# Grouping of the adaLN column-strip matmuls into PE scheduling steps of per-tensor size

A Trainium2 kernel in Tile, reviewed for correctness before it was run.

## The reference

~~~python
import jax, jax.numpy as jnp
from jax import lax
import numpy as np
D_MODEL = 1024
BATCH = 1
SEQ = 1024
DEPTH = 1
GRID_W = 64
CTX_LEN = 256
N_MIXERS = 2
N_A_LAYERS = (DEPTH + N_MIXERS - 1) // N_MIXERS
N_B_LAYERS = DEPTH // N_MIXERS
POOL_WINDOWS = (2, 4, 8, 16)
POOL_GROUPS = 4
POOL_GROUP_DIM = D_MODEL // POOL_GROUPS
NA_HEADS = 16
NA_HEAD_DIM = D_MODEL // NA_HEADS
WIN_H = 8
WIN_W = 16
COL_BAND = 2 * WIN_W
D_FF = 2816
CONV_W = 3
ADA_CHUNKS = 6
EPS = 1e-6
NEG_INF = -1e30
kernel_name = 'hybrid_pool_natten_dit_block'
def rms_norm(x, g):
    x32 = x.astype(jnp.float32)
    y = x32 * lax.rsqrt(jnp.mean(x32 * x32, axis=-1, keepdims=True) + EPS)
    return (y * g.astype(jnp.float32)).astype(x.dtype)
def modulate(h, shift, scale):
    return h * (1 + scale) + shift
def ada_mods(cond, w, b):
    mods = (jax.nn.silu(cond) @ w + b)[..., None, :]
    return jnp.split(mods, ADA_CHUNKS, axis=-1)
def centred_window_mean(u, w):
    n = u.shape[1]
    u32 = u.astype(jnp.float32)
    cs = jnp.concatenate([jnp.zeros_like(u32[:, :1]), jnp.cumsum(u32, axis=1)], axis=1)
    t = jnp.arange(n)
    lo = jnp.maximum(t - w // 2, 0)
    hi = jnp.minimum(t + w // 2, n)
    cnt = (hi - lo).astype(jnp.float32)
    return ((cs[:, hi] - cs[:, lo]) / cnt[None, :, None]).astype(u.dtype)
def pool_mixer(u, w_groups, scale):
    outs = []
    for g, win in enumerate(POOL_WINDOWS):
        ug = u[..., g * POOL_GROUP_DIM:(g + 1) * POOL_GROUP_DIM]
        outs.append((centred_window_mean(ug, win) - ug) @ w_groups[g])
    return jnp.concatenate(outs, axis=-1) * scale
def depthwise_conv(h, w, b):
    n = h.shape[1]
    p = CONV_W // 2
    hp = jnp.pad(h, ((0, 0), (p, p), (0, 0)))
    out = b
    for j in range(CONV_W):
        out = out + hp[:, j:j + n] * w[j]
    return out
def conv_ffn(u, w_up, conv_w, conv_b, w_down):
    h = depthwise_conv(u @ w_up, conv_w, conv_b)
    gate, val = jnp.split(h, 2, axis=-1)
    return (jax.nn.gelu(gate) * val) @ w_down
def column_band_tables():
    n_cb = GRID_W // WIN_W
    qcol = np.arange(GRID_W).reshape(n_cb, WIN_W)
    band_start = np.clip(np.arange(n_cb) * WIN_W - WIN_W // 2, 0, GRID_W - COL_BAND)
    band = band_start[:, None] + np.arange(COL_BAND)[None]
    win_start = np.clip(qcol - WIN_W // 2, 0, GRID_W - WIN_W)
    kc = band[:, None, :]
    valid = (kc >= win_start[..., None]) & (kc < win_start[..., None] + WIN_W)
    dc = np.clip(kc - qcol[..., None] + WIN_W - 1, 0, 2 * WIN_W - 2)
    return band, valid, dc
def split_heads(t, n_parts):
    bsz, n, _ = t.shape
    t = t.reshape(bsz, n, n_parts, NA_HEADS, NA_HEAD_DIM)
    return [jnp.transpose(t[:, :, j], (0, 2, 1, 3)) for j in range(n_parts)]
def context_self_attention(uc, w_qkv, w_o):
    bsz, m, _ = uc.shape
    q_c, k_c, v_c = split_heads(uc @ w_qkv, 3)
    s = jnp.einsum('bhqd,bhkd->bhqk', q_c, k_c).astype(jnp.float32) * (NA_HEAD_DIM ** -0.5)
    p = jax.nn.softmax(s, axis=-1).astype(v_c.dtype)
    o = jnp.einsum('bhqk,bhkd->bhqd', p, v_c)
    return jnp.transpose(o, (0, 2, 1, 3)).reshape(bsz, m, D_MODEL) @ w_o
def neighbourhood_attention(u, uc, w_qkv, w_o, rpb):
    bsz, n, _ = u.shape
    rows = n // GRID_W
    kh = min(WIN_H, rows)
    n_cb = GRID_W // WIN_W
    nk = kh * COL_BAND
    scale = NA_HEAD_DIM ** -0.5
    band, valid, dc = column_band_tables()
    band_idx = jnp.asarray(band)
    col_valid = jnp.asarray(valid)
    dc_idx = jnp.asarray(dc)
    q, k, v = [t.reshape(bsz, NA_HEADS, rows, GRID_W, NA_HEAD_DIM) for t in split_heads(u @ w_qkv, 3)]
    k_c, v_c = split_heads(uc @ w_qkv[:, D_MODEL:], 2)
    def row_block(r):
        s0 = jnp.clip(r - kh // 2, 0, rows - kh)
        q_r = lax.dynamic_index_in_dim(q, r, axis=2, keepdims=False)
        q_r = q_r.reshape(bsz, NA_HEADS, n_cb, WIN_W, NA_HEAD_DIM)
        def gather_band(t):
            t_r = lax.dynamic_slice_in_dim(t, s0, kh, axis=2)
            t_b = t_r[:, :, :, band_idx]
            return jnp.moveaxis(t_b, 3, 2).reshape(bsz, NA_HEADS, n_cb, nk, NA_HEAD_DIM)
        k_b, v_b = gather_band(k), gather_band(v)
        dr_idx = s0 + jnp.arange(kh) - r + WIN_H - 1
        bias = rpb[:, dr_idx[:, None, None, None], dc_idx[None]]
        bias = jnp.where(col_valid[None, None], bias.astype(jnp.float32), NEG_INF)
        bias = jnp.moveaxis(bias, 1, 3).reshape(NA_HEADS, n_cb, WIN_W, nk)
        s_lat = jnp.einsum('bhnqd,bhnkd->bhnqk', q_r, k_b).astype(jnp.float32) * scale + bias
        s_ctx = jnp.einsum('bhnqd,bhcd->bhnqc', q_r, k_c).astype(jnp.float32) * scale
        p = jax.nn.softmax(jnp.concatenate([s_lat, s_ctx], axis=-1), axis=-1).astype(v.dtype)
        o = (jnp.einsum('bhnqk,bhnkd->bhnqd', p[..., :nk], v_b)
             + jnp.einsum('bhnqc,bhcd->bhnqd', p[..., nk:], v_c))
        return o.reshape(bsz, NA_HEADS, GRID_W, NA_HEAD_DIM)
    o = lax.map(row_block, jnp.arange(rows))
    return jnp.transpose(o, (1, 0, 3, 2, 4)).reshape(bsz, n, D_MODEL) @ w_o
def setup_inputs(seed: int = 0) -> dict:
    key = jax.random.key(seed)
    ks = jax.random.split(key, 19)
    D = D_MODEL
    G = POOL_GROUP_DIM
    def nrm(k, shape, s):
        return jax.random.normal(k, shape, jnp.float32) * s
    return {
        'x': nrm(ks[0], (BATCH, SEQ, D), 1.0),
        'c': nrm(ks[1], (BATCH, D), 1.0),
        'ctx': nrm(ks[2], (BATCH, CTX_LEN, D), 1.0),
        'c_ctx': nrm(ks[3], (D,), 1.0),
        'ada_w': nrm(ks[4], (DEPTH, D, ADA_CHUNKS * D), 0.5 * D ** -0.5),
        'ada_b': nrm(ks[5], (DEPTH, ADA_CHUNKS * D), 0.02),
        'mix_pre_g': 1.0 + nrm(ks[6], (DEPTH, D), 0.05),
        'mix_post_g': 1.0 + nrm(ks[7], (DEPTH, D), 0.05),
        'ffn_pre_g': 1.0 + nrm(ks[8], (DEPTH, D), 0.05),
        'ffn_post_g': 1.0 + nrm(ks[9], (DEPTH, D), 0.05),
        'pool_w': nrm(ks[10], (N_A_LAYERS, POOL_GROUPS, G, G), G ** -0.5),
        'pool_scale': 1.0 + nrm(ks[11], (N_A_LAYERS, D), 0.1),
        'na_w_qkv': nrm(ks[12], (N_B_LAYERS, D, 3 * D), D ** -0.5),
        'na_w_o': nrm(ks[13], (N_B_LAYERS, D, D), D ** -0.5),
        'na_rpb': nrm(ks[14], (N_B_LAYERS, NA_HEADS, 2 * WIN_H - 1, 2 * WIN_W - 1), 0.5),
        'ffn_w_up': nrm(ks[15], (DEPTH, D, 2 * D_FF), D ** -0.5),
        'ffn_conv_w': nrm(ks[16], (DEPTH, CONV_W, 2 * D_FF), CONV_W ** -0.5),
        'ffn_conv_b': nrm(ks[17], (DEPTH, 2 * D_FF), 0.02),
        'ffn_w_down': nrm(ks[18], (DEPTH, D_FF, D), D_FF ** -0.5),
    }
def reference(x, c, ctx, c_ctx, ada_w, ada_b, mix_pre_g, mix_post_g, ffn_pre_g, ffn_post_g,
              pool_w, pool_scale, na_w_qkv, na_w_o, na_rpb,
              ffn_w_up, ffn_conv_w, ffn_conv_b, ffn_w_down):
    for i in range(DEPTH):
        last = i == DEPTH - 1
        j = i // N_MIXERS
        sh1, sc1, g1, sh2, sc2, g2 = ada_mods(c, ada_w[i], ada_b[i])
        csh1, csc1, cg1, csh2, csc2, cg2 = ada_mods(c_ctx, ada_w[i], ada_b[i])
        u = modulate(rms_norm(x, mix_pre_g[i]), sh1, sc1)
        if i % N_MIXERS == 0:
            y = pool_mixer(u, pool_w[j], pool_scale[j])
            if not last:
                uc = modulate(rms_norm(ctx, mix_pre_g[i]), csh1, csc1)
                yc = pool_mixer(uc, pool_w[j], pool_scale[j])
        else:
            uc = modulate(rms_norm(ctx, mix_pre_g[i]), csh1, csc1)
            y = neighbourhood_attention(u, uc, na_w_qkv[j], na_w_o[j], na_rpb[j])
            if not last:
                yc = context_self_attention(uc, na_w_qkv[j], na_w_o[j])
        x = x + g1 * rms_norm(y, mix_post_g[i])
        if not last:
            ctx = ctx + cg1 * rms_norm(yc, mix_post_g[i])
        f = conv_ffn(modulate(rms_norm(x, ffn_pre_g[i]), sh2, sc2),
                     ffn_w_up[i], ffn_conv_w[i], ffn_conv_b[i], ffn_w_down[i])
        x = x + g2 * rms_norm(f, ffn_post_g[i])
        if not last:
            fc = conv_ffn(modulate(rms_norm(ctx, ffn_pre_g[i]), csh2, csc2),
                          ffn_w_up[i], ffn_conv_w[i], ffn_conv_b[i], ffn_w_down[i])
            ctx = ctx + cg2 * rms_norm(fc, ffn_post_g[i])
    return x
_drawn_inputs = setup_inputs
def setup_inputs(seed=0):
    import zlib
    import numpy as np
    out = dict(_drawn_inputs(seed))
    spreads = {}
    factors = {'mix_pre_g': 3.61,
     'mix_post_g': 3.759,
     'ffn_pre_g': 3.001,
     'ffn_post_g': 3.77,
     'ffn_conv_b': 7.456}
    for name, (base, spread) in spreads.items():
        noise = np.random.default_rng([zlib.crc32(name.encode()), seed]).standard_normal(out[name].shape)
        drawn = base * np.exp(spread * noise) if base else spread * noise
        out[name] = __import__('jax').numpy.asarray(drawn.astype(out[name].dtype))
    for name, factor in factors.items():
        out[name] = (out[name] * factor).astype(out[name].dtype)
    return out
~~~

## The kernel before

This version passed the check below.

Parts that the change does not touch are left out, as marked.

~~~python
import heapq
from contextlib import ExitStack
import concourse.bass as bass
import concourse.tile as tile
from concourse import mybir
from concourse.masks import make_identity
from concourse._compat import with_exitstack
F32 = mybir.dt.float32
F32R = mybir.dt.float32r
AF = mybir.ActivationFunctionType
ALU = mybir.AluOpType
PSUM = bass.MemoryType.PSUM
DRAM = bass.MemoryType.DRAM
P = 128
D = 1024
T = 1024
H = 512
NK = D // P
NT = T // P
FF = 2816
NF = FF // P
NH = NF // 2
G = 4
BW = 144
ED = 8
EPS = 1e-6
NPAGE = 50
NBANK = 8
NPLAIN = 1
TUNE = {
    "yorder": (1, 3, 4, 2, 5, 6, 0, 7),
    "spare1": 8,
    "spare2": 8,
    "strips": ("sh1",),
    "LA": 8,
    "OA": 6,
    "x1rank": 1000,
    "dma":
        "x.1 x.0 x.2 x.3 x.4 x.5 x.6 x.7 sc1.0 sc1.1 sc1.2 sc1.3 sc1.4 sc1.5 sc1.6 sc1.7 ab pw.1 pw.0 gr g1.0 "
        "g1row g1.1 g1.2 g1.3 g1.4 g1.5 g1.6 g1.7 a2.0.0.0 a2.1.0.0 a2.0.0.1 a2.1.0.1 a2.0.0.2 a2.1.0.2 "
        "a2.0.0.3 a2.1.0.3 sh1.0 sh1.1 sh1.2 w.0 w.22 sh1.3 sh1.4 sh1.5 sh1.6 sh1.7 cv a2.0.1.0 a2.1.1.0 "
        "a2.0.1.1 a2.1.1.1 a2.0.1.2 a2.1.1.2 a2.0.1.3 a2.1.1.3 w.1 w.23 w.24 w.2 w.3 w.25",
    "early": 0,
    "quarters": ((0, 0), (1, 0), (0, 1), (1, 1)),
}
BIAS = {"y4": 4, "tl0": 6, "a2m0": -2, "a2f0": 2, "g1q": -15, "edge": -30, "pool": -30, "tr01": -8, "z6": 8, "y1": 4, "tr11": -30, "upa0": 15, "conv": 8, "m1": 8}
class Schedule:
    def __init__(self, room):
        self.room = dict(room)
        self.ops, self.kind, self.hist, self.uses = [], {}, {}, {}
        self.cls = ""
    def tile(self, kind, *names):
        for n in names:
            self.kind[n] = kind
    def op(self, eng, fn, r="", w="", after=(), rank=None, spare=0):
        i = len(self.ops)
        eng = [eng] if isinstance(eng[0], str) else list(eng)
        deps, names = set(after), set()
        for keys, wr in ((r, False), (w, True)):
            for k in keys.split():
                n, _, part = k.partition(":")
                names.add(n)
                h = self.hist.setdefault(n, {})
                if part not in h:
                    h[part] = [None, []]
                for q, (lw, rd) in h.items():
                    if q == part or not q or not part:
                        if lw is not None:
                            deps.add(lw)
                        if wr:
                            deps.update(rd)
                if wr:
                    for q in h:
                        if q == part or not part:
                            h[q] = [i, []]
                else:
                    h[part][1].append(i)
        deps.discard(i)
        for n in names:
            self.uses[n] = self.uses.get(n, 0) + 1
        self.ops.append(dict(eng=eng, fn=fn, deps=deps, names=names, rank=rank, spare=spare, bias=BIAS.get(self.cls, 0.0)))
        return i
    def lag(self, a, b):
        return {"D": 0.9}.get(a, 0.2) if a != b else 0.0
    def order(self):
        n = len(self.ops)
        succ = [[] for _ in range(n)]
        for i, o in enumerate(self.ops):
            for d in o["deps"]:
                succ[d].append(i)
        tail = [0.0] * n
        for i in range(n - 1, -1, -1):
            o = self.ops[i]
            e = o["eng"][0][0]
            tail[i] = o["eng"][0][1] + max([tail[s] + self.lag(e, self.ops[s]["eng"][0][0]) for s in succ[i]], default=0.0)
            o["prio"] = tail[i] + o["bias"] if o["rank"] is None else o["rank"]
        left = [len(o["deps"]) for o in self.ops]
        ready_t = [0.0] * n
        free, uses, held = dict(self.room), dict(self.uses), set()
        engines = {e for o in self.ops for e, _ in o["eng"]}
        busy = dict.fromkeys(engines, 0.0)
        cand = {e: set() for e in engines}
        waiting, ends, out = [], [], []
        def open_(i):
            heapq.heappush(waiting, (ready_t[i], i))
        for i in range(n):
            if not left[i]:
                open_(i)
        now, done = 0.0, 0
        while done < n:
            while waiting and waiting[0][0] <= now + 1e-9:
                _, i = heapq.heappop(waiting)
                for e, _ in self.ops[i]["eng"]:
                    cand[e].add(i)
            while ends and ends[0][0] <= now + 1e-9:
                _, i = heapq.heappop(ends)
                done += 1
                for m in self.ops[i]["names"]:
                    uses[m] -= 1
                    if not uses[m] and m in self.kind:
                        free[self.kind[m]] += 1
            moved = True
            while moved:
                moved = False
                for e in sorted(engines):
                    if busy[e] > now + 1e-9 or not cand[e]:
                        continue
                    for i in sorted(cand[e], key=lambda i: (-self.ops[i]["prio"], i)):
                        o = self.ops[i]
                        dur = dict(o["eng"])[e]
                        e0, d0 = o["eng"][0]
                        if e != e0:
                            ahead = sum(self.ops[q]["eng"][0][1] for q in cand[e0]
                                        if self.ops[q]["eng"][0][0] == e0 and self.ops[q]["prio"] > o["prio"])
                            if max(busy[e0], now) + ahead + d0 <= now + dur:
                                continue
                        new = [m for m in o["names"] if m in self.kind and m not in held]
                        need = {}
                        for m in new:
                            need[self.kind[m]] = need.get(self.kind[m], 0) + 1
                        if any(free[k] < c + o["spare"] for k, c in need.items()):
                            continue
                        for k, c in need.items():
                            free[k] -= c
                        held.update(new)
                        for x, _ in o["eng"]:
                            cand[x].discard(i)
                        busy[e] = now + dur
                        heapq.heappush(ends, (now + dur, i))
                        out.append((now, len(out), i, e))
                        for s in succ[i]:
                            ready_t[s] = max(ready_t[s], now + dur + self.lag(e, self.ops[s]["eng"][0][0]))
                            left[s] -= 1
                            if not left[s]:
                                open_(s)
                        moved = True
                        break
            nxt = [t for t in busy.values() if t > now + 1e-9]
# ... lines 159 to 162 left out
            if not nxt and done < n:
                stuck = [(e, len(c)) for e, c in cand.items()]
                raise RuntimeError(f"schedule stuck at {now} {stuck} {free} {done}/{n} {sorted(m for m in held if uses[m])}")
            now = min(nxt, default=now)
# ... lines 167 to 171 left out
def pool_ffn_block(ctx, tc, x, c_cols, ada, ada2, ada_bc, ada_br, gains_c, gains_r, pool_w,
                   band, band_e, w_up, conv, w_down, out):
    nc = tc.nc
    V, A, PL, PE = nc.vector, nc.scalar, nc.gpsimd, nc.tensor
    ADD, SUB, MUL = ALU.add, ALU.subtract, ALU.mult
    const = ctx.enter_context(tc.tile_pool(name="const", bufs=1))
    pages = ctx.enter_context(tc.tile_pool(name="pages", bufs=1))
    psum = ctx.enter_context(tc.tile_pool(name="psum", bufs=NBANK, space=PSUM))
    dram = ctx.enter_context(tc.tile_pool(name="dram", bufs=1, space=DRAM))
    ctx.enter_context(tc.manual_schedule())
    S = Schedule({"page": NPAGE, "bank": NBANK})
    op = S.op
    tiles = {}
    def t(name):
        if name not in tiles:
            n = name.replace("~", "_").replace(".", "_")
            if S.kind[name] == "page":
                tiles[name] = pages.tile([P, 1024], F32R if name[-1] == "~" else F32, name=n, tag="page", bufs=NPAGE)
            else:
                tiles[name] = psum.tile([P, H], F32, name=n, tag="ps")
        return tiles[name]
    def lo_(name, h):
        return t(name)[:, h * H:(h + 1) * H]
    def pg(*names):
        S.tile("page", *names)
    def bk(*names):
        S.tile("bank", *names)
    def cst(name, shape):
        return const.tile(shape, F32, name=name, tag=name)
# ... lines 201 to 222 left out
    def pool1(n, k=1):
        return ("P", k * (0.06 + 1.1e-3 * n))
    def pe(us):
        return ("E", us)
    order = [0]
    def load(ap, name, spare=0, fixed=False, part=None, after=(), r="", us=1.32):
# ... lines 229 to 232 left out
        def fn(e):
            o = t(name) if part is None else lo_(name, part)
            e.dma_start(out=o, in_=ap)
        w = name if part is None else f"{name}:{part}"
# ... lines 237 to 239 left out
    ident, ones = cst("ident", [P, P]), cst("ones", [P, P])
    eps, scx, sel = cst("eps", [P, 1]), cst("scx", [P, NK, 32]), cst("sel", [P, 4])
    sc, th = cst("sc", [P, NK]), cst("th", [P, NK])
    z, zs = cst("z", [P, 2, G, ED]), cst("zs", [P, 2, NK, ED])
    a1, sh1 = cst("a1", [P, NK]), cst("sh1", [P, NK])
    a2 = [cst(f"a2_{h}", [P, 4]) for h in range(2)]
    sh2 = [cst(f"sh2_{h}", [P, 4]) for h in range(2)]
    pg("psr")
# ... lines 248 to 264 left out
    A.activation(th, cc, AF.Tanh, scale=0.5)
    A.activation(cst("root", [P, 1]), eps, AF.Sqrt)
    V.tensor_scalar(th, th, 0.5, 0.5, MUL, ADD)
    V.tensor_tensor(sc, th, cc, MUL)
    V.tensor_copy(scx, sc[:, :, None].to_broadcast([P, NK, 32]))
    PF = [f for i in range(NPLAIN) for f in (i, NF + i)]
    def wload(f, **kw):
        pg(f"w.{f}")
        load(w_up[f].rearrange("p k f -> p (k f)"), f"w.{f}", **kw)
    def small_load(o, ap, w, us):
        order[0] += 1
        op(("D", us), lambda e: e.dma_start(out=o() if callable(o) else o, in_=ap), "", w, rank=1e6 - order[0])
    pg("g1")
    op(("P", 0.9), lambda e: e.memset(t("g1"), 0.0), "", "g1")
    chunk = {"sc1": 1, "g1": 2, "sh1": 0}
    for item in TUNE["dma"].split():
        n, *k = item.split(".")
        k = [int(v) for v in k]
        sp = dict(fixed=True, spare=TUNE["spare2" if n in ("a2", "w") else "spare1"] if n != "x" else 0)
        if n == "x":
            pg(item)
            load(x[k[0] * P:(k[0] + 1) * P], item, **sp)
        elif n in chunk:
            pg(item)
            load(ada[chunk[n], :, k[0], :], item, **sp)
        elif n == "a2":
            pg(item)
            load(ada2[k[0], k[1], :, k[2]], item, **sp)
        elif n == "w":
            wload(k[0], **sp)
        elif n == "pw":
            pg(item)
            load(pool_w[:, k[0]], item, **sp)
        elif n == "gr":
            pg("grb")
            small_load(lambda: t("grb"), gains_r[1:2].partition_broadcast(P), "grb", 1.4)
        elif n == "g1row":
            small_load(lambda: t("g1")[0:1, :], ada_br[0:1], "g1", 0.1)
        elif n == "ab":
            small_load(abc, ada_bc, "abc", 0.1)
            small_load(gc, gains_c, "gc", 0.1)
        else:
            small_load(cv, conv, "cv", 0.3)
    stat = {}
    def squares(key, srcs, names, junk, bank):
        ms = stat["m" + key] = cst("ms" + key, [P, len(srcs)])
        for i, (src, n) in enumerate(zip(srcs, names)):
            def fn(e, i=i, src=src):
                s = src()
                w = s.shape[-1]
                e.activation(t(junk)[:, i * w:i * w + w], s, AF.Square, scale=1.0 / 32.0, accum_out=ms[:, i:i + 1])
            op(("A", 0.57 if bank else 0.2 + 0.83e-3 * 1024 / len(srcs)), fn, n,
               f"m{key}:{i} {junk}:{i}" if len(srcs) > 1 else f"m{key}:{i} {junk}")
    def rstd(key, n):
        r = stat["r" + key] = cst("rs" + key, [P, 1])
        ms = stat["m" + key]
        def fn(e):
            e.activation(r, ms[:, n - 1:n], AF.Sqrt, bias=ms[:, n - 2:n - 1] if n > 1 else eps)
        for k in range(n - 1):
            op(("A", 0.25), lambda e, k=k: e.activation(ms[:, k:k + 1], ms[:, k:k + 1], AF.Identity,
                                                        bias=ms[:, k - 1:k] if k else eps),
               f"m{key}:{k - 1}" if k else "", f"m{key}:{k}")
        op(("A", 0.25), fn, f"m{key}:{n - 2} m{key}:{n - 1}" if n > 1 else f"m{key}", f"q{key}")
        op(("V", 0.2), lambda e: e.reciprocal(r, r), f"q{key}", f"r{key}")
    def bcast(name, key, dst):
        pg(dst)
        for h in range(2):
            b = f"rb.{key}.{h}"
            bk(b)
            op(pe(1.9), lambda e, b=b, h=h: e.matmul(t(b), ones[0:1, :], t(name)[0:1, h * H:(h + 1) * H], start=True, stop=True),
               name, b, rank=1e6)
            op(("V", 0.6), lambda e, b=b, h=h: e.tensor_copy(lo_(dst, h), t(b)), b, f"{dst}:{h}")
    def macs(key, n, first=True):
        acc = f"{key}" if not first else f"{key}.acc"
        if first:
            pg(acc)
        for k in range(n):
            def fn(e, k=k):
                w = t(f"{key}.{k}")
                s = sc[:, k:k + 1]
                if k == 0 and first:
                    e.tensor_scalar(t(acc), w, s, None, MUL)
                else:
                    e.scalar_tensor_tensor(t(acc), w, s, t(acc), MUL, ADD)
            if k < n - 1 or first:
                op(dve(1024), fn, f"{key}.{k}", acc)
                continue
            for h in range(2):
                op(dve(H), lambda e, k=k, h=h: e.scalar_tensor_tensor(
                    lo_(acc, h), lo_(f"{key}.{k}", h), sc[:, k:k + 1], lo_(acc, h), MUL, ADD), f"{key}.{k}", f"{acc}:{h}")
    def halves(v):
        return v.rearrange("p (h m) -> p h m", h=2)
    def col_sums(key, n, fin, deps, w):
        b = f"cs.{key}"
        bk(b)
        def fn(e):
            for k in range(n):
                e.matmul(t(b)[:, k:k + 1], t(f"{key}.acc")[:, k * P:(k + 1) * P], ones[:, 0:1], start=k == 0, stop=True,
                         skip_group_check=True)
        op(pe(0.22 * n), fn, f"{key}.acc", b)
        op(("V", 0.25), lambda e: fin(halves(t(b)[:, 0:n])), f"{b} {deps}", w)
    def strips(key, pieces):
        b = f"st.{key}"
        bk(b)
        pg(f"{key}.acc")
        for n in range(0, len(pieces), 2):
            def fn(e, n=n):
                for page, parts in pieces[n:n + 2]:
                    for lo, k, q in parts:
                        e.matmul(t(b)[32 * q:32 * q + 32, :], scx[:, k, :], lo_(page, lo), start=n == 0, stop=True,
                                 skip_group_check=True)
            op(pe(0.92), fn, " ".join(page for page, _ in pieces[n:n + 2]), b)
        op(act(H), lambda e: e.copy(lo_(f"{key}.acc", 0), t(b)), b, f"{key}.acc")
    def strip_sums(key, n, fin, deps, w, two=False):
        b = f"cs.{key}"
        bk(b)
        def fn(e):
            for m in range(4):
                e.matmul(t(b)[:, 2 * m:2 * m + 2], t(f"{key}.acc")[:, m * P:(m + 1) * P], sel[:, 2:4] if two else sel[:, 0:2],
                         start=m == 0, stop=True, skip_group_check=True)
        op(pe(0.9), fn, f"{key}.acc", b)
        op(("V", 0.45 if two else 0.25), lambda e: fin(t(b)[:, 0:8].rearrange("p (m h) -> p h m", h=2)), f"{b} {deps}", w)
    S.cls = "pool"
    bcast("psr", "psr", "psrb")
    def bview(j):
        return t(f"band.{j}")[:, 0:G * BW].rearrange("p (g w) -> p g w", g=G)
    for j in range(NT):
        pg(f"band.{j}")
        squares(f"x{j}", [lambda j=j: t(f"x.{j}")], [f"x.{j}"], f"band.{j}", False)
        rstd(f"x{j}", 1)
        def bands(e, j=j):
            r = stat[f"rx{j}"]
            scale(e, t(f"band.{j}")[:, 0:G * BW], t("bnd")[:, 0:G * BW], r)
            if j == 0:
                scale(e, bview(j)[:, :, ED:2 * ED], bnde[:, 0], r)
            if j == NT - 1:
                scale(e, bview(j)[:, :, P:P + ED], bnde[:, 1], r)
        op(("V", 0.45) if 0 < j < NT - 1 else ("V", 0.7), bands, f"rx{j} bnd bnde", f"band.{j}")
    def pool_mm(e, h, g, cx, j, first, last):
        ch = (2 * g + cx) * P
        o = j * P - ED
        lo, hi = max(o, h * H), min(j * P + P + ED, h * H + H)
        e.matmul(t(f"dq.{h}.{g}.{cx}")[:, lo - h * H:hi - h * H], t(f"x.{j}")[:, ch:ch + P],
                 bview(j)[:, g, lo - o:hi - o], start=first, stop=last, skip_group_check=True)
    GC = [(g, cx) for g in range(G) for cx in range(2)]
    for h in range(2):
        for g, cx in GC:
            bk(f"dq.{h}.{g}.{cx}")
        pg(*[f"dt.{h}.{g}" for g in range(G)])
    def evac(h, g, cx):
        op(act(H), lambda e: e.copy(lo_(f"dt.{h}.{g}", cx), t(f"dq.{h}.{g}.{cx}")), f"dq.{h}.{g}.{cx}",
           f"dt.{h}.{g}:{cx}")
    J0 = 1
    for j in (1, 0, 2, 3, 4):
        if j < 4:
            dq0 = op(pe(2.08), lambda e, j=j: [pool_mm(e, 0, g, cx, j, j == J0, g == 0 and j == 3) for g, cx in GC],
                     f"x.{j} band.{j}", " ".join(f"dq.0.{g}.{cx}" for g, cx in GC))
        else:
            for g, cx in GC:
                if g > 0:
                    op(pe(0.26), lambda e, g=g, cx=cx: pool_mm(e, 0, g, cx, 4, False, True), "x.4 band.4", f"dq.0.{g}.{cx}")
                evac(0, g, cx)
    for g, cx in GC:
        def fn(e, g=g, cx=cx):
            for j in range(3, 8):
                pool_mm(e, 1, g, cx, j, j == 3, j == 7)
        op(pe(1.3), fn, " ".join(f"x.{j} band.{j}" for j in range(3, 8)), f"dq.1.{g}.{cx}")
        evac(1, g, cx)
    bk("zq")
    op(pe(0.25), lambda e: e.matmul(t("zq")[:, 0:2 * G * ED], ones, bnde.rearrange("p a g e -> p (a g e)"),
                                    start=True, stop=True), "bnde", "zq", after=[dq0])
    op(act(64), lambda e: e.copy(z.rearrange("p a g e -> p (a g e)"), t("zq")[:, 0:2 * G * ED]), "zq", "z")
    S.cls = "sc1"
    sums = {True: strip_sums, False: col_sums}
    eight = lambda key: [(f"{key}.{k}", [(lo, k, 2 * (k % 2) + lo) for lo in range(2)]) for k in range(NK)]
    if "sc1" in TUNE["strips"]:
        strips("sc1", eight("sc1"))
    else:
        macs("sc1", NK)
    S.cls = "psc"
    for i in range(2):
        def fn(e, i=i):
            v = t(f"pw.{i}").rearrange("p (g k c) -> p g k c", g=2, k=2)
            s = t("psrb").rearrange("p (g c) -> p g c", g=G)[:, 2 * i:2 * i + 2, None, :]
            e.tensor_tensor(v, v, s.to_broadcast([P, 2, 2, 256]), MUL)
        op(dve(1024), fn, "psrb", f"pw.{i}")
    S.cls = "a1"
    def a1_fin(q):
        V.tensor_tensor(halves(a1), q, halves(abc[:, 1, :]), ADD)
        V.scalar_tensor_tensor(a1, a1, 1.0, gc[:, 0, :], ADD, MUL)
    sums["sc1" in TUNE["strips"]]("sc1", NK, a1_fin, "abc gc", "a1")
    S.cls = "wa"
    pg("wa.0", "wa.1")
    for i in range(2):
        for n in range(2):
            def fn(e, i=i, n=n):
                for gk in (2 * n, 2 * n + 1):
                    ss = slice(gk * 256, (gk + 1) * 256)
                    scale(e, t(f"wa.{i}")[:, ss], t(f"pw.{i}")[:, ss], a1[:, 4 * i + gk:4 * i + gk + 1])
            op([dve1(256, 2), act(256, 2)], fn, f"a1 pw.{i}", f"wa.{i}:{n}")
    S.cls = "edge"
    pg("de.0", "de.1")
    def dview(e):
        return t(f"de.{e}").rearrange("p (a b) -> p a b", b=P)
    for e_ in range(2):
        e0 = 0 if e_ == 0 else 384
        for n in range(2):
            def fn(e, s=e_, e0=e0, n=n):
                for g in (2 * n, 2 * n + 1):
                    dv = t(f"dt.{s}.{g}").rearrange("p (a b) -> p a b", b=H)[:, :, e0:e0 + P]
                    e.tensor_tensor(dview(s)[:, 2 * g:2 * g + 2, :], dv,
                                    a1[:, 2 * g:2 * g + 2, None].to_broadcast([P, 2, P]), MUL)
            op(dve(256, 2), fn, f"a1 dt.{e_}.{2 * n} dt.{e_}.{2 * n + 1}", f"de.{e_}:{n}")
    S.cls = "g1"
    bk("g1q.0", "g1q.1")
    macs("g1", NK, first=False)
    for h in range(2):
        op(pe(0.86), lambda e, h=h: e.matmul(t(f"g1q.{h}"), ones, lo_("g1", h), start=True, stop=True), f"g1:{h}",
           f"g1q.{h}")
    S.cls = "g1q"
    for h in range(2):
        op(dve(H), lambda e, h=h: e.tensor_tensor(lo_("grb", h), t(f"g1q.{h}"), lo_("grb", h), MUL),
           f"g1q.{h}", f"grb:{h}")
    S.cls = "sh1"
    if "sh1" in TUNE["strips"]:
        strips("sh1", eight("sh1"))
    else:
        macs("sh1", NK)
    S.cls = "sh1f"
    def sh1_fin(q):
        V.tensor_tensor(halves(sh1), q, halves(abc[:, 0, :]), ADD)
    sums["sh1" in TUNE["strips"]]("sh1", NK, sh1_fin, "abc", "sh1")
    for e_ in range(2):
        def fn(e, s=e_):
            e.tensor_tensor(zs[:, s].rearrange("p (g k) e -> p g k e", k=2),
                            z[:, s, :, None, :].to_broadcast([P, G, 2, ED]),
                            sh1.rearrange("p (g k) -> p g k", k=2)[:, :, :, None].to_broadcast([P, G, 2, ED]), MUL)
            te = dview(s)[:, :, 0:ED] if s == 0 else dview(s)[:, :, P - ED:P]
            e.tensor_tensor(te, te, zs[:, s], ADD)
        op(("V", 0.4), fn, "sh1 z", f"de.{e_}")
    x1d = [dram.tile([P, D], F32, name=f"x1d{j}", tag=f"x1d{j}") for j in range(NT)]
    YO = TUNE['yorder']
    for n, j in enumerate(YO):
        S.cls = f"y{n}"
        pg(f"ty.{j}", f"xn.{j}")
# ... lines 510 to 512 left out
        for b in range(2):
            def fn(e, j=j, h=h, tl=tl, edge=edge, b=b):
                for g in (2 * b, 2 * b + 1):
                    for k in range(2):
# ... lines 517 to 522 left out
                        e.matmul(t(f"yq.{j}.{b}")[:, (g % 2) * 256:(g % 2 + 1) * 256], lt, rt,
                                 start=(k == 0 and g % 2 == 0), stop=(k == 1), skip_group_check=True)
            op(pe(2.0), fn, f"de.{h}:{b} pw.{b}" if edge else f"dt.{h}.{2 * b} dt.{h}.{2 * b + 1} wa.{b}",
               f"yq.{j}.{b}", spare=2)
        squares(f"y{j}", [lambda j=j, b=b: t(f"yq.{j}.{b}") for b in range(2)], [f"yq.{j}.{b}" for b in range(2)],
                f"xn.{j}", True)
        rstd(f"y{j}", 2)
        S.cls = f"m{n}"
        for b in range(2):
            op(dve(H), lambda e, j=j, b=b: e.tensor_tensor(lo_(f"ty.{j}", b), t(f"yq.{j}.{b}"), lo_("grb", b), MUL),
               f"yq.{j}.{b} grb:{b}", f"ty.{j}:{b}")
        op(("V", 1.25), lambda e, j=j: e.scalar_tensor_tensor(t(f"x.{j}"), t(f"ty.{j}"), stat[f"ry{j}"], t(f"x.{j}"), MUL, ADD),
# ... lines 535 to 538 left out
        op([dve1(1024), act(1024)], lambda e, j=j: scale(e, t(f"xn.{j}"), t(f"x.{j}"), stat[f"rz{j}"]),
           f"x.{j} rz{j}", f"xn.{j}")
        op(("D", 1.46), lambda e, j=j: e.dma_start(out=x1d[j], in_=t(f"x.{j}")), f"x.{j}", f"x1d.{j}", rank=TUNE['x1rank'] + n)
    S.cls = ""
    for h in range(2):
        S.cls = f"a2m{h}"
        strips(f"a2.{h}", [(f"a2.{n}.{h}.{kk}", [(k, 2 * kk + k, 2 * n + k) for k in range(2)])
                           for kk in range(4) for n in range(2)])
        def fin(q, h=h):
            s = slice(4 * h, 4 * h + 4)
            V.tensor_tensor(a2[h], q[:, 0], abc[:, 3, s], ADD)
            V.tensor_tensor(sh2[h], q[:, 1], abc[:, 2, s], ADD)
            V.scalar_tensor_tensor(a2[h], a2[h], 1.0, gc[:, 1, s], ADD, MUL)
        S.cls = f"a2f{h}"
        strip_sums(f"a2.{h}", 4, fin, "abc gc", f"mod.{h}", two=True)
    def split(src, name, after=(), rd=""):
        pg(f"{name}h~", f"{name}l~")
# ... lines 556 to 558 left out
    def half(name, i):
        return lo_(f"{name}h~", i), lo_(f"{name}l~", i)
    for f in PF:
        S.cls = f"pl{f}"
        split(f"w.{f}", f"pl.{f}.")
    HALF = ((1, 2, 3, 4), (5, 6, 7, 0))
    for h in range(2):
        for k in range(NK):
# ... lines 567 to 571 left out
            def fn(e, h=h, k=k, q=q):
                for jj in range(4):
                    e.transpose(t(q)[:, jj * P:(jj + 1) * P], t(f"xn.{HALF[h][jj]}")[:, k * P:(k + 1) * P], ident)
            op(pe(0.7), fn, " ".join(f"xn.{j}" for j in HALF[h]), q)
            c, kh = k // 4, k % 2
            S.cls = f"ut{h}{k // 4}"
            mod = lambda e, o, i, k=k, c=c: affine(e, o, i, a2[c][:, k % 4:k % 4 + 1], sh2[c][:, k % 4:k % 4 + 1])
            if c == 0:
                op([("V", 0.72), ("A", 0.66)], lambda e, u=u, kh=kh, q=q, mod=mod: mod(e, lo_(u, kh), t(q)),
                   f"{q} mod.{c}", f"{u}:{kh}")
            else:
                op(act(H), lambda e, u=u, kh=kh, q=q: e.copy(lo_(u, kh), t(q)), q, f"{u}:{kh}")
                op([("A", 0.66), ("V", 0.46)], lambda e, u=u, kh=kh, mod=mod: mod(e, lo_(u, kh), lo_(u, kh)),
                   f"mod.{c}", f"{u}:{kh}")
    BN = (("11", "12"), ("21", "22"))
    def bname(k, h):
        return f"B{BN[k // 4][h]}.{(k // 2) % 2}."
    for h in range(2):
        for k in range(NK):
            u, b, kh = f"u.{k // 2}.{h}", bname(k, h), k % 2
            S.cls = f"b{h}{k // 4}"
            pg(f"{b}h~", f"{b}l~")
            op([("A", 0.52), ("V", 0.40)], lambda e, u=u, b=b, kh=kh: copy(e, lo_(f"{b}h~", kh), lo_(u, kh)),
               f"{u}:{kh}", f"{b}h~:{kh}")
            op(dve(H), lambda e, u=u, b=b, kh=kh: e.tensor_tensor(
                lo_(f"{b}l~", kh), lo_(u, kh), lo_(f"{b}h~", kh).bitcast(F32), SUB),
               f"{u}:{kh} {b}h~:{kh}", f"{b}l~:{kh}")
    def mm3(e, o, a, b, s, first, last):
        (ah, al), (bh, bl) = a, b
        e.matmul(o, ah[:, s], bh, start=first, stop=False, skip_group_check=True)
        e.matmul(o, ah[:, s], bl, start=False, stop=False, skip_group_check=True)
        e.matmul(o, al[:, s], bh, start=False, stop=last, skip_group_check=True)
    chain = []
    def step(us, fn, r, w, after=()):
        i = op(pe(us), fn, r, w, after=list(after) + chain[-1:])
        chain.append(i)
        return i
# ... lines 609 to 615 left out
    def up_add(o, b, part):
# ... lines 617 to 619 left out
        op(("V", 0.6 if part == 0 else 0.67), fn, b, f"{o}:{part}")
    def prod(bank, a, i, b, us=2.72, start=True, stop=True):
        def fn(e):
            for k in range(4):
                mm3(e, t(bank), half(a, i) if i is not None else (lo_(a, 0), lo_(a, 1)), half(f"B{b}.{k // 2}.", k % 2),
                    slice(k * P, (k + 1) * P), start and k == 0, stop and k == 3)
        an = f"{a}h~ {a}l~" if i is not None else a
        return step(us, fn, f"{an} " + " ".join(f"B{b}.{c}.h~ B{b}.{c}.l~" for c in range(2)), bank)
    def add_to(o, b, part):
        op(dve(H), lambda e: e.tensor_tensor(lo_(o, part), t(b), lo_(o, part), ADD), b, f"{o}:{part * H}")
    def copy_to(o, b, part):
        op(act(H), lambda e: e.copy(lo_(o, part), t(b)), b, f"{o}:{part * H}")
    first = {}
    def gates(i):
        return [first[i - 1]] if i - 1 in first and i >= NPLAIN + TUNE["early"] else []
    def pair_head(i):
        rg = f"w.{i}"
# ... lines 637 to 650 left out
    for f in PF:
        bk(f"hq.{f}.0", f"hq.{f}.1")
        pg(f"h.{f}")
    for n, (c, h) in enumerate(TUNE["quarters"]):
        if n == 2:
            for i in range(NPLAIN, NPLAIN + TUNE["early"]):
                pair_head(i)
        S.cls = "main"
# ... lines 659 to 683 left out
    gd = [dram.tile([P, T], F32, name=f"gd{f}", tag=f"gd{f}") for f in range(NF)]
# ... lines 685 to 703 left out
    for i in range(NPLAIN, NF):
        if i >= NPLAIN + TUNE["early"]:
            pair_head(i)
        rg, rv, oa = f"w.{i}", f"w.{NF + i}", gates(i)
        s12, s34, a22 = f"s12.{i}", f"s34.{i}", f"a22.{i}~"
        pg(s12, s34, a22)
        S.cls = "upa" if i > NPLAIN else "upa0"
        op(dve(H), lambda e, rv=rv, s=s12: e.tensor_tensor(lo_(s, 0), lo_(rv, 0), lo_(rv, 1), ADD), rv, f"{s12}:0", after=oa)
        op(dve(H), lambda e, rg=rg, s=s12: e.tensor_tensor(lo_(s, 1), lo_(s, 0), lo_(rg, 0), SUB), f"{rg} {s12}:0",
           f"{s12}:1", after=oa)
        split(s12, f"s12.{i}.", after=oa)
        op(dve(H), lambda e, rg=rg, rv=rv, s=s34: e.tensor_tensor(lo_(s, 0), lo_(rg, 0), lo_(rv, 0), SUB), f"{rg} {rv}",
           f"{s34}:0", after=oa)
        op(dve(H), lambda e, rg=rg, s=s34, s2=s12: e.tensor_tensor(lo_(s, 1), lo_(rg, 1), lo_(s2, 1), SUB),
           f"{rg} {s12}:1", f"{s34}:1", after=oa)
        split(s34, f"s34.{i}.", after=oa)
        op(act(H), lambda e, rv=rv, a=a22: e.copy(lo_(a, 0), lo_(rv, 1)), rv, f"{a22}:0", after=oa)
        op(dve(H), lambda e, rv=rv, a=a22: e.tensor_tensor(lo_(a, 1), lo_(rv, 1), lo_(a, 0).bitcast(F32), SUB),
           f"{rv} {a22}:0", f"{a22}:1", after=oa)
        X, Z = f"X.{i}", f"Z.{i}"
# ... lines 724 to 741 left out
        gate(i)
    base = len(chain)
    steps = [(p, f) for p in (1, 5, 6, 3, 7, 4, 2) for f in range(NH)]
    LA, OA = TUNE['LA'], TUNE['OA']
# ... lines 746 to 750 left out
    def tt1(o, oh, a, ah, b, bh, al, after):
        op(dve(H), lambda e: e.tensor_tensor(lo_(o, oh), lo_(a, ah), lo_(b, bh), al), f"{a}:{ah} {b}:{bh}", f"{o}:{oh}",
           after=after)
    def down_operand(s, p, f, la, oa):
# ... lines 755 to 796 left out
    def at(s):
        if s >= 0:
            s = s // NH * (NH + 3) + s % NH
        return [chain[base + s]]
    for s, (p, f) in enumerate(steps):
        if p == 2:
            break
# ... lines 804 to 812 left out
        if f < NH - 1:
            step(2.72, fn, f"o.{p}.{f}.h~ o.{p}.{f}.l~", " ".join(f"{q}.{m}" for m in range(4)))
            continue
        for m in range(4):
            def fn(e, p=p, f=f, q=q, m=m):
                o = f"o.{p}.{f}."
                mm3(e, t(f"{q}.{m}"), half(o, 0), half(o, 1), slice(m * P, (m + 1) * P), False, True)
            step(0.68, fn, f"o.{p}.{f}.h~ o.{p}.{f}.l~", f"{q}.{m}")
            if p == 1:
# ... lines 822 to 844 left out
    for h in range(2):
        op(pe(0.86), lambda e, h=h: e.matmul(t(f"g2q.{h}"), ones, lo_("g2", h), start=True, stop=True), f"g2:{h}", f"g2q.{h}")
        op(dve(H), lambda e, h=h: e.tensor_tensor(lo_("gr2", h), t(f"g2q.{h}"), lo_("gr2", h), MUL), f"g2q.{h}", f"gr2:{h}")
    S.cls = ""
    p4 = base + 5 * (NH + 3)
# ... lines 850 to 859 left out
    def finish(c, j, spans, bank=None):
        pg(f"jk.{j}")
        key = f"o{j}"
        ms = stat["m" + key] = cst("ms" + key, [P, len(spans)])
        def src(lo, hi):
            return t(bank)[:, 0:hi - lo] if bank and (lo, hi) == spans[-1] else cols(c, lo, hi)
        for i, (lo, hi) in enumerate(spans):
            op(("A", 0.2 + 0.83e-3 * (hi - lo)), lambda e, i=i, lo=lo, hi=hi: e.activation(
                cols(f"jk.{j}", lo, hi), src(lo, hi), AF.Square, scale=1.0 / 32.0, accum_out=ms[:, i:i + 1]),
               bank if bank and i == len(spans) - 1 else f"{c}:{lo}", f"m{key}:{i} jk.{j}:{lo}")
        rstd(key, len(spans))
        for lo, hi in spans:
            op(dve(hi - lo), lambda e, lo=lo, hi=hi: e.tensor_tensor(cols(c, lo, hi), src(lo, hi), cols("gr2", lo, hi), MUL),
               f"gr2:{lo // H}" + (f" {bank}" if bank and (lo, hi) == spans[-1] else ""), f"{c}:{lo}")
        outs = [(H, T)] + [s for s in spans if s[1] <= H]
        for lo, hi in outs:
            ks = " ".join(f"{c}:{q}" for q, r in spans if lo <= q < hi)
            op(dve(hi - lo, 1.1), lambda e, lo=lo, hi=hi: e.scalar_tensor_tensor(cols(c, lo, hi), cols(c, lo, hi), stat[f"r{key}"],
                                                                           cols(f"x1.{j}", lo, hi), MUL, ADD),
# ... lines 879 to 888 left out
    last.remove((0, *end))
    last.insert(len(last) - 2 * NH + 2, (0, *end))
    for f, m, (lo, hi) in last:
        b = f"yb.{m}.{lo}"
# ... lines 893 to 914 left out
def _bands(np):
    band = np.zeros((P, G, BW), np.float32)
    edge = np.zeros((P, 2, G, ED), np.float32)
    tin = np.arange(P)[:, None]
    for g, w in enumerate((2, 4, 8, 16)):
        to = np.arange(BW)[None] - ED
        band[:, g] = ((tin >= to - w // 2) & (tin < to + w // 2)) * np.float32(1.0 / w)
# ... lines 922 to 928 left out
def kernel(**inputs):
# ... lines 930 to 958 left out
    args = [nc.dram_tensor(k, v.shape, mybir.dt.from_np(v.dtype), kind="ExternalInput").ap()
            for k, v in arrays.items()]
    args.append(nc.dram_tensor("out_x", (T, D), F32, kind="ExternalOutput").ap())
# ... lines 962 to 966 left out
~~~

## The change

The strip products turn pages of the modulation weights into column sums on the tensor engine, and until now the scheduler placed them two pages at a time. The change lets a table, `TUNE["visit"]`, say how many pages each scheduled step takes: two steps of four for `a2.0`, 2-2-4 for `a2.1`, and 6-2 for `sh1`. Larger steps mean fewer visits of the PE to the strip work and a shorter hold of its PSUM bank. The matmuls, their order and their accumulation bank stay as they were.

~~~diff
--- before.py
+++ after.py
@@ -39,8 +39,9 @@
         "x.1 x.0 x.2 x.3 x.4 x.5 x.6 x.7 sc1.0 sc1.1 sc1.2 sc1.3 sc1.4 sc1.5 sc1.6 sc1.7 ab pw.1 pw.0 gr g1.0 "
         "g1row g1.1 g1.2 g1.3 g1.4 g1.5 g1.6 g1.7 a2.0.0.0 a2.1.0.0 a2.0.0.1 a2.1.0.1 a2.0.0.2 a2.1.0.2 "
         "a2.0.0.3 a2.1.0.3 sh1.0 sh1.1 sh1.2 w.0 w.22 sh1.3 sh1.4 sh1.5 sh1.6 sh1.7 cv a2.0.1.0 a2.1.1.0 "
         "a2.0.1.1 a2.1.1.1 a2.0.1.2 a2.1.1.2 a2.0.1.3 a2.1.1.3 w.1 w.23 w.24 w.2 w.3 w.25",
+    "visit": {"sc1": (2, 2, 2, 2), "a2.0": (4, 4), "a2.1": (2, 2, 4), "sh1": (6, 2)},
     "early": 0,
     "quarters": ((0, 0), (1, 0), (0, 1), (1, 1)),
 }
 BIAS = {"y4": 4, "tl0": 6, "a2m0": -2, "a2f0": 2, "g1q": -15, "edge": -30, "pool": -30, "tr01": -8, "z6": 8, "y1": 4, "tr11": -30, "upa0": 15, "conv": 8, "m1": 8}
@@ -366,15 +367,17 @@
     def strips(key, pieces):
         b = f"st.{key}"
         bk(b)
         pg(f"{key}.acc")
-        for n in range(0, len(pieces), 2):
-            def fn(e, n=n):
-                for page, parts in pieces[n:n + 2]:
+        n = 0
+        for m in TUNE["visit"][key]:
+            def fn(e, n=n, m=m):
+                for i, (page, parts) in enumerate(pieces[n:n + m]):
                     for lo, k, q in parts:
-                        e.matmul(t(b)[32 * q:32 * q + 32, :], scx[:, k, :], lo_(page, lo), start=n == 0, stop=True,
+                        e.matmul(t(b)[32 * q:32 * q + 32, :], scx[:, k, :], lo_(page, lo), start=n + i < 2, stop=True,
                                  skip_group_check=True)
-            op(pe(0.92), fn, " ".join(page for page, _ in pieces[n:n + 2]), b)
+            op(pe(0.46 * m), fn, " ".join(page for page, _ in pieces[n:n + m]), b)
+            n += m
         op(act(H), lambda e: e.copy(lo_(f"{key}.acc", 0), t(b)), b, f"{key}.acc")
     def strip_sums(key, n, fin, deps, w, two=False):
         b = f"cs.{key}"
         bk(b)
~~~

## The check

The check is the build for the chip, then a run in the instruction-level simulator with its race detector on. The run must end, and the outputs must be finite and agree with the reference within bounds. The ways it can end:

A. it passes
B. a data race: two accesses to the same memory (SBUF, PSUM or DRAM) that nothing orders, a PSUM bank conflict among them
C. a semaphore race: a wait that different increments can meet, or an increment or clear that is not ordered with a wait and can change what the wait sees
D. deadlock or hang: instructions wait on each other for ever, whether the build finds the cycle, the simulator stops, or the run times out
E. NaN or inf turns up in an output or on the way
F. wrong values: finite, but they differ from the reference by more than the check allows
G. a read of memory that was never written or still holds another tile's data, or an access out of bounds
H. the build refuses the kernel: no space, an operand or instruction that the hardware rules do not allow, or a check of the builder such as low-precision accumulation
I. the chip stops the program with an error

## The review, before the run

**Coverage of the pieces.** `strips` is called with `sh1`, `a2.0` and `a2.1`. `sc1` goes through `macs`, because `TUNE["strips"]` is `("sh1",)`. All three keys exist in the table. Each list has eight pieces: `eight(key)` gives `NK` = 8, and the `a2` list gives 4×2. The visits sum to 8 in every row: 4+4, 2+2+4, 6+2, and 2×4 for the unused `sc1`. No page is skipped or taken twice.

**Closures.** `def fn(e, n=n, m=m)` binds both values before `n += m`. The read list `pieces[n:n + m]` is built at once by the `join`. The pages declared to `op` are therefore the pages `fn` reads later.

**PSUM start flags (`st.{key}`).** This is where regrouping most easily goes wrong. `start=n == 0` would have been true for all four or six pieces of a larger first visit, and would have wiped earlier sums. The new test is `start=n + i < 2`, the global piece index.
- For `sh1`, piece 0 writes quadrants 0 and 1, and piece 1 writes 2 and 3 (`2 * (k % 2) + lo`).
- For `a2`, the pieces run `n` inside `kk`. Piece 0 has `2*n+k` = 0, 1 and piece 1 has 2, 3.

Each quadrant gets exactly one starting matmul, and the other three add. The Trainium skill's PSUM page says a start clears the bits of the bank only in the quadrants written. Piece 1 therefore does not disturb piece 0. No quadrant is read unwritten by the copy of `t(b)`.

**Order and numerics.** Successive visits write the same bank key, so the write-after-write dependency keeps them in sequence. The per-quadrant summation order is unchanged. `e.copy(lo_(f"{key}.acc", 0), t(b))` reads the bank after the last visit.

**Races.** No wait or semaphore is written by hand here. The accesses go through the same tiles, so Tile orders load, matmul, copy and slot reuse as before.

**Page slots.** A visit of m pages needs m loads landed together, so pages live longer. The DMA order matches the piece order: `a2.0.0.0 a2.1.0.0 a2.0.0.1 a2.1.0.1` is one visit of `a2.0`. The dangerous case is `sh1`, with six pages held while `w.0` and `w.22` also load between them.

A pessimistic count before the y tiles drain:

| pages | count |
|---|---|
| `x` | 8 |
| `dt` | 8 |
| `wa`, `pw`, `de` | 6 |
| `grb` and one acc | 2 |
| unconsumed `a2` | 8 |
| `sh1.0`–`sh1.5` | 6 |
| `w.0`, `w.22` | 2 |

That is 40 of 50, leaving 10 free. A load with `spare=8` needs 9. If loads do stall, the ready `a2.0` visits release four pages each. The six inner y tiles need no `sh1`, and `yorder` puts 0 and 7 last. They release `dt`, and their `x1d` stores release `x`. Compute steps are not bound by the spare of 8 pages, so there is no cycle.

**Banks.** A strip bank is taken at the first visit. Larger first visits delay that and shorten the hold. The y steps keep `spare=2`, so a strip or sum can still find a bank.

**Emission order.** `order()` hands out a slot only after every user of the old holder has been issued and has ended in the model. The emitted order therefore cannot wait on itself. The duration `pe(0.46 * m)` equals the old 0.92 at m = 2 and affects only ordering.

**Least trust.** The greedy scheduler re-plans the whole kernel after any change in durations. The up and down phases, partly omitted here, run near the page limit. A stuck plan would raise `schedule stuck` at build. The perturbation is early and small, and nothing in the visible code makes that likely.

Chances: A 93%, B 1%, C 0.5%, D 2%, E 0.5%, F 1%, G 0.5%, H 1%, I 0.5%.

Forecast: A.

## The result

The version passed the check.

## An earlier try

An earlier version of this change gave wrong values:

~~~text
output 0 (1, 1024, 1024): relative error 7.627e-02 (under 2e-2 is asked for); farthest at (0, 147, 256): -1.2442985773086548 for -3.244856357574463
~~~

From that version to this one:

~~~diff
--- before.py
+++ after.py
@@ -365,21 +365,21 @@
         op(pe(0.22 * n), fn, f"{key}.acc", b)
         op(("V", 0.25), lambda e: fin(halves(t(b)[:, 0:n])), f"{b} {deps}", w)
     def strips(key, pieces):
         b = f"st.{key}"
         bk(b)
         pg(f"{key}.acc")
         n = 0
         for m in TUNE["visit"][key]:
             def fn(e, n=n, m=m):
-                for page, parts in pieces[n:n + m]:
+                for i, (page, parts) in enumerate(pieces[n:n + m]):
                     for lo, k, q in parts:
-                        e.matmul(t(b)[32 * q:32 * q + 32, :], scx[:, k, :], lo_(page, lo), start=n == 0, stop=True,
+                        e.matmul(t(b)[32 * q:32 * q + 32, :], scx[:, k, :], lo_(page, lo), start=n + i < 2, stop=True,
                                  skip_group_check=True)
             op(pe(0.46 * m), fn, " ".join(page for page, _ in pieces[n:n + m]), b)
             n += m
         op(act(H), lambda e: e.copy(lo_(f"{key}.acc", 0), t(b)), b, f"{key}.acc")
     def strip_sums(key, n, fin, deps, w, two=False):
         b = f"cs.{key}"
         bk(b)
         def fn(e):
             for m in range(4):
~~~

## Which parts matter

Each of these was run through the same check:

- the change without its part at lines 370 to 376 (from `for n in range(0, len(pieces), 2):`) of the kernel before: passed the check

## Why

**The start flags keep the sums right.** Each strip bank collects eight pieces in four 32-partition quadrants. For `sh1`, `2 * (k % 2) + lo` sends even pieces to quadrants 0 and 1 and odd pieces to 2 and 3. For `a2`, quadrant `2 * n + k` gives the same pattern, since `n` runs inside `kk`. Pieces 0 and 1 are thus the first writers of the four quadrants, and every later piece must add. `start=n + i < 2` says this by global piece index, so the size of a visit no longer matters.

**The earlier try decides this point.** It had the same visits but kept `start=n == 0`, and it came back at relative error 7.627e-02. With that test, every matmul of the first visit starts its quadrant afresh:

| strip | first visit | surviving starts | lost pieces |
|---|---|---|---|
| `a2.0` | 4 | 2, 3 | 0, 1: contraction blocks 0 and 1 of 8, for scale and shift |
| `a2.1` | 2 | 0, 1 | none |
| `sh1` | 6 | 4, 5 | 0 to 3: half of the contraction |

The failure was finite and raised no error. The old kernel was safe with `n == 0` only because its first visit always had two pieces, each in its own pair of quadrants.

The farthest point helps to separate the strips. Row 147 lies in row tile 1. In the code shown, `sh1` enters only through `zs`, on the first `ED` columns of `de.0` and the last `ED` of `de.1`, which serve the first and last eight rows. The three-tap convolution carries that one row further. The error at row 147 therefore comes from `a2.0`, which modulates every row.

**Closures.** `op` stores `fn` and calls nothing, so `def fn(e, n=n, m=m)` must bind both values. With `m` left free, the `sh1` step of six would run with the last `m`, 2, and pieces 2 to 5 would never be multiplied (not run). The read list is joined at once from the same slice, so declared and real reads agree.

**Coverage.** The visits sum to 8 in each row of the table. A row that summed to less would drop pages, and nothing in the code shown asserts the sum (not run).

**Order.** All visits of a strip write key `b`, so `deps.add(lw)` chains them, and the `e.copy` that reads `b` follows the last one. The simulator's race detector found nothing.

**Pages and banks.** The pass shows that `order()` found a plan and that the build accepted the order. It does not show how near the 50 pages or 8 banks came to running out.

**What stays open.** Leaving out the new loop while keeping the table passed. That is the old two-page loop with a table that nothing reads, so it says only that the table alone is inert. No run has the `sh1` loss by itself. In the reference a constant shift cancels in the window mean minus itself, so that loss might not have shown at all. No timing was shown, so any gain from larger visits is unproven.

## On a chip

The sums rest on a start clearing only the quadrants it writes, which the Trainium skill's PSUM page reports as measured on trn2 silicon; that page also quotes AWS that different column tiles may use one bank at the same time. No run of this kernel on a chip is shown, and whether larger visits save time there rests on nothing shown.

## The review in hindsight

The forecast of A was right. The deciding step was the start-flag paragraph: it saw that `start=n == 0` would have been true for "all four or six pieces of a larger first visit" and would have wiped earlier sums, then mapped pieces 0 and 1 to the four quadrants. The earlier try failed on exactly that test.

The page count has a real gap. It says the inner y tiles "release `dt`, and their `x1d` stores release `x`", but each of them also takes `ty.{j}` and `xn.{j}`, and `xn` stays until the transposes. The `x` release is therefore close to a swap. After six inner tiles the eight `dt` pages are still freed, and the pass shows that a plan was found, so the conclusion stands, but the figure of 40 was not a true upper bound.

## What to carry to other kernels

When matmuls that accumulate into one PSUM bank are regrouped, write the start flag from what each matmul writes first, not from which batch it stands in. List the quadrant of every piece: where a quadrant holds one sum over the same columns, as here, and a start opens it, that start belongs on the first writer and on no later piece, because a second start there discards the earlier partial sum, in this kernel with no error. A batch-based test can be right for one size of the first batch and wrong for another, as the old kernel and the failing try, both with `start=n == 0`, showed.
